# A change to a kernel

A Trainium2 kernel in raw Bass. Each change is traced through the code before it is run; then its result is given, and at the end why.

## The inputs

From the reference program:

~~~python
D_MODEL = 1024
BATCH = 1
SEQ = 128
DEPTH = 2
DEC_BATCH = 1
DEC_SEQ = 512
PAST_LEN = 128
GRID_W = 64
Q_BLOCK = 128
EPS = 1e-6
ROPE_THETA = 10000.0
H_A = 4
DH_A = 32
H_B = 4
DH_B = 64
WIN_R = 8
WIN_C = 16
H_C = 4
Q_LORA = 256
KV_LORA = 128
NOPE_C = 32
ROPE_C = 32
DV_C = 64
CONV_CH = 256
CONV_K = 31
N_BRANCH = 4
N_GROUPS = 4
EXPERTS_PER_GROUP = 4
N_EXPERTS = 16
TOP_K = 2
D_EXPERT = 256
A_QK = H_A * 2 * DH_A
A_V = H_A * 2 * DH_A
B_W = H_B * DH_B
IN_SIZES = (A_QK, A_QK, A_V, B_W, B_W, B_W, Q_LORA, KV_LORA, ROPE_C, 2 * CONV_CH)
IN_COLS = 2 * A_QK + A_V + 3 * B_W + Q_LORA + KV_LORA + ROPE_C + 2 * CONV_CH
kernel_name = 'hybrid_diffusion_prefix_step'
~~~

The reference program's inputs, by name, type and shape:

~~~text
x_prompt: float32 [1, 128, 1024]
x_sample: float32 [1, 512, 1024]
cache_a_k: float32 [1, 2, 128, 4, 64]
cache_a_v: float32 [1, 2, 128, 4, 64]
cache_b_k: float32 [1, 2, 128, 4, 64]
cache_b_v: float32 [1, 2, 128, 4, 64]
cache_c_kv: float32 [1, 2, 128, 128]
cache_c_krope: float32 [1, 2, 128, 32]
c: float32 [1, 1024]
c_ctx: float32 [1024]
norm1_g: float32 [2, 1024]
norm2_g: float32 [2, 1024]
w_ada: float32 [2, 1024, 6144]
b_ada: float32 [2, 6144]
w_in: float32 [2, 1024, 2464]
a_lambda: float32 [2, 4, 32]
a_subln_g: float32 [2, 64]
a_wo: float32 [2, 256, 1024]
b_rpb: float32 [2, 4, 15, 31]
b_wo: float32 [2, 256, 1024]
c_q_norm_g: float32 [2, 256]
c_kv_norm_g: float32 [2, 128]
c_wuq: float32 [2, 256, 256]
c_wukv: float32 [2, 128, 384]
c_wo: float32 [2, 256, 1024]
d_conv_w: float32 [2, 31, 256]
d_conv_b: float32 [2, 256]
d_ln_g: float32 [2, 256]
d_ln_b: float32 [2, 256]
d_wo: float32 [2, 256, 1024]
w_gate: float32 [2, 1024, 4096]
b_gate: float32 [2, 4096]
w_out: float32 [2, 1024, 1024]
moe_w_group: float32 [2, 1024, 4]
moe_b_group: float32 [2, 4]
moe_w_expert: float32 [2, 1024, 16]
moe_b_expert: float32 [2, 16]
moe_w1: float32 [2, 16, 1024, 512]
moe_w2: float32 [2, 16, 256, 1024]
final_norm_g: float32 [1024]
~~~

## The kernel

This version passes the check below. Parts that the changes do not touch are left out, as marked.

~~~python
import math
from contextlib import ExitStack
import concourse.bass as bass
import numpy as np
from concourse import mybir
F32 = mybir.dt.float32
F16 = mybir.dt.float16
BF16 = mybir.dt.bfloat16
I32 = mybir.dt.int32
ALU = mybir.AluOpType
ACT = mybir.ActivationFunctionType
AX_X = mybir.AxisListType.X
ds = bass.ds
P = 128
LAYERS = 2
D = 1024
KC = D // P
CTX, LAT = 128, 512
TOK = CTX + LAT
# ... lines 20 to 31 left out
ADA_UNITS = 6 * D // 256
ADA_SLOTS = 4
ADA_POOL = 1024
IN_UNITS = 10
WO_UNITS = 4
GATE_UNITS = 16
OUT_UNITS = 4
V_IN = 0
V_WO = V_IN + IN_UNITS
V_GATE = V_WO + WO_UNITS
V_OUT = V_GATE + GATE_UNITS
V_ALL = V_OUT + OUT_UNITS
# ... lines 44 to 52 left out
    def __init__(self, sem, per_layer, before=0):
        self.sem, self.per_layer, self.before = sem, per_layer, before
    def __call__(self, layer, n):
        return self.sem, layer * self.per_layer + (self.before + n)
def build(nc, t):
    ctx = ExitStack()
    with ctx:
        def sb(name, shape, dt=F32):
            return ctx.enter_context(nc.sbuf_tensor(name, shape, dt))
        def sig(name, per_layer=0, before=0):
            return Signal(ctx.enter_context(nc.semaphore(name)), per_layer, before)
        xT = sb("xT", [P, KC, TOK])
# ... lines 65 to 68 left out
        whi = [sb(f"whi{j}", [P, 2048], F16) for j in range(2)]
        wlo = [sb(f"wlo{j}", [P, 2048], F16) for j in range(2)]
# ... lines 71 to 77 left out
        ones = sb("ones", [P, P])
# ... lines 79 to 92 left out
        schi = sb("schi", [P, KC, 2], F16)
        sclo = sb("sclo", [P, KC, 2], F16)
        ada = sb("ada", [P, 6 * KC, 2])
# ... lines 96 to 111 left out
        PS = ctx.enter_context(nc.psum_tensor("PS", [P, 4, 1024], F32))
        proj = arena[:, 0:TILES * TOKCOLS].rearrange("p (t n) -> p t n", t=TILES)
        AR = TILES * TOKCOLS * 2
# ... lines 115 to 128 left out
        mhi = ab[:, AR + 16384:AR + 21504].rearrange("p (c k) -> p c k", c=KC)
        mlo = ab[:, AR + 21504:AR + 26624].rearrange("p (c k) -> p c k", c=KC)
# ... lines 131 to 141 left out
        awf = [arena[:, 2048 * n:2048 * (n + 1)] for n in range(ADA_SLOTS)]
        apt = [arena[:, 8192 + 1024 * n:8192 + 1024 * (n + 1)].bitcast(F16) for n in range(2 * ADA_SLOTS)]
        awhi, awlo = apt[0:ADA_SLOTS], apt[ADA_SLOTS:]
        xtok = arena[:, 16384:16384 + TILES * D].rearrange("p (t n) -> p t n", t=TILES)
        ytok = arena[:, 0:TILES * D].rearrange("p (t n) -> p t n", t=TILES)
        xsq = scratch[:, 0:1280].rearrange("p (s n) -> p s n", s=2)
        xsq1 = arena[:, 21792:23072].rearrange("p (s n) -> p s n", s=2)
# ... lines 149 to 196 left out
        iota, before = rk[:, 0:P], rk[:, P:2 * P]
# ... lines 198 to 206 left out
        def pr(pair):
            return PS[:, pair, 384:1024]
        SEG = [(0, CTX), (CTX, TOK)]
# ... lines 210 to 216 left out
        w_lo = sig("w_lo", V_ALL, 1)
        wo_lo = sig("wo_lo", WO_UNITS, 1)
        a_in = [sig(f"a_in{n}", ADA_UNITS // ADA_SLOTS * 16) for n in range(ADA_SLOTS)]
        a_hi = sig("a_hi", ADA_UNITS)
        a_lo = sig("a_lo", ADA_UNITS, 1)
        a_lo_dve = sig("a_lo_dve", ADA_UNITS, 1)
        ada_used = sig("ada_used", ADA_UNITS, ADA_SLOTS)
# ... lines 224 to 240 left out
        sq_ready = sig("sq_ready", 16)
        sq_used = sig("sq_used", 16)
# ... lines 243 to 304 left out
        b_done = sig("b_done", 32)
        m_used = sig("m_used", 32, 2)
        m_ready = sig("m_ready", 8)
# ... lines 308 to 314 stand in the diff
        rexp_ready = sig("rexp_ready", 1)
        htk_ready = sig("htk_ready", 8)
        rows_out = sig("rows_out", 16)
# ... lines 318 to 345 left out
        def passes(pe, out, st_hi, st_lo, mv_hi, mv_lo, first, last):
            for n, (st, mv) in enumerate(((st_hi, mv_hi), (st_hi, mv_lo), (st_lo, mv_hi))):
                ins = pe.matmul(out, st, mv, start=first and n == 0, stop=last and n == 2)
            return ins
        def passes640(pe, pair, st_hi, st_lo, mv_hi, mv_lo, first, last):
            for n, (st, mv) in enumerate(((st_hi, mv_hi), (st_hi, mv_lo), (st_lo, mv_hi))):
                for a, b in SEG:
                    ins = pe.matmul(pr(pair)[:, a:b], st, mv[:, a:b], start=first and n == 0, stop=last and n == 2)
            return ins
        def ran_before(eng):
            b, ran = (eng.value_load(loopi[0:1, n:n + 1], min_val=0, max_val=LAYERS * (PAIRS + 1)) for n in (0, 2))
# ... lines 357 to 369 left out
        def _(sp):
            for dst, src in ((ident, t["k_ident"]),
# ... lines 372 to 376 left out
                sp.dma_start(dst[:] if not isinstance(dst, bass.AP) else dst, src).then_inc(consts_in.sem, 16)
            with sp.Fori(0, LAYERS) as l:
                def free(v):
                    sp.wait_ge(*w_lo(l, v - 1))
                def wcols(w, off, n=256):
                    return w[ds(l, 1), :, off:off + n].rearrange("o (k p) n -> p (o k) n", p=P)
                def ada_load(u, j):
                    sp.dma_start(awf[j].rearrange("p (k n) -> p k n", k=KC),
                                 t["w_ada"][ds(l, 1), :, ds(u * 256, 256)]
                                 .rearrange("o (k p) n -> p (o k) n", p=P)).then_inc(a_in[j].sem, 16)
# ... lines 387 to 416 left out
                with sp.Fori(0, ADA_UNITS // ADA_SLOTS - 1) as i:
                    for j in range(ADA_SLOTS):
                        sp.wait_ge(started.sem, 1)
                        sp.wait_ge(*a_lo(l, i * ADA_SLOTS + (j + 1)))
                        sp.wait_ge(*a_lo_dve(l, i * ADA_SLOTS + (j + 1)))
                        ada_load(i * ADA_SLOTS + (ADA_SLOTS + j), j)
                for u in range(IN_UNITS):
# ... lines 424 to 426 left out
                    if u == 0:
                        sp.dma_start(tie[:, :], t["k_tie"]).then_inc(cache_in.sem, 16)
                        sp.wait_ge(*ada_used(l, ADA_UNITS - 1))
# ... lines 430 to 467 left out
                with sp.Fori(0, KC // 2) as d2:
                    for b in range(4):
                        sp.wait_ge(*w_lo(l, d2 * 4 + (V_GATE + b - 1)))
# ... lines 471 to 473 left out
                with sp.Fori(0, 2) as i:
                    for j in range(2):
                        sp.wait_ge(*w_lo(l, i * 2 + (V_OUT + j - 1)))
# ... lines 477 to 490 left out
                sp.wait_ge(*w_lo(l, V_ALL))
                sp.wait_ge(*y_done(l, 8))
                for j in range(2):
                    for q in range(3):
                        load(slice(j, j + 1), j, q)
# ... lines 496 to 500 left out
                with sp.Fori(0, m) as i:
# ... lines 502 to 509 left out
            sp.wait_ge(*own_out(LAYERS - 1, 6 * 16))
# ... lines 511 to 516 left out
        def _(pe):
            pe.wait_ge(*consts_in(0, 7 * 16))
            for tile in range(TILES):
                if tile == 4:
                    pe.wait_ge(*x_even(0, 1))
                for k in range(KC):
                    ins = pe.transpose(PS[:, tile % 4, k * P:(k + 1) * P], xtok[:, tile, k * P:(k + 1) * P], ident[:, :])
                ins.then_inc(xt_done.sem, 1)
            pe.wait_ge(*x_odd(0, 1))
# ... lines 526 to 539 stand in the diff
                    pe.transpose(bank(6)[:, 104 + 32 * c:104 + 32 * c + CONV_K], cwrow[:, c * P:(c + 1) * P],
                                 ident[0:CONV_K, 0:CONV_K])
                pe.transpose(bank(6)[0:31, 168:228], rprow[:, :], ident[0:60, 0:60]).then_inc(par_t.sem, 1)
                pe.wait_ge(*rp_ready(l, 1))
                for g in range(8):
                    if g >= 4:
                        pe.wait_ge(*bias_ready(l, g - 3))
                    for kl in range(8):
                        kc = 8 * g + kl
                        for part in range(3):
# ... lines 550 to 566 stand in the diff
                        for k in range(KC):
                            if u == 0 and c == 0:
                                pe.wait_ge(*h_ready(l, k + 1))
                            w = slice(k * 256 + c * P, k * 256 + (c + 1) * P)
                            ins = passes640(pe, 2 * u + c, whi[u][:, w], wlo[u][:, w], hhi[:, k, :], hlo[:, k, :],
                                            k == 0, k == KC - 1)
                        ins.then_inc(du_done.sem, 1)
                for u in range(2, IN_UNITS):
                    n = 256 if u < IN_UNITS - 1 else 160
                    pe.wait_ge(*w_lo(l, V_IN + u + 1))
                    for tile in range(TILES):
                        g = (u - 2) * TILES + tile
                        if g == LN_MEAN:
                            pe.wait_ge(*proj_ready(l, g - 2))
                            pe.wait_ge(*cv_ready(l, 1))
                            for (a, b), z0 in zip(SEG, (0, CTX + PAD)):
                                for c in range(2):
                                    ins = pe.matmul(pr(0)[:, a:b], ones[:, :], zacc[:, c, z0:z0 + b - a],
                                                    start=c == 0, stop=c == 1)
                            ins.then_inc(mu_done.sem, 1)
                        if g == LN_VAR:
                            for c in range(2):
                                pe.wait_ge(*zsq_ready(l, c + 1))
                                for a, b in SEG:
                                    ins = pe.matmul(pr(1)[:, a:b], ones[:, :], zsg[:, c, a:b], start=c == 0, stop=c == 1)
# ... lines 592 to 600 left out
                        for k in range(KC):
                            ins = passes(pe, bank(g % 8, n), hhi[:, k, tile * P:(tile + 1) * P],
                                         hlo[:, k, tile * P:(tile + 1) * P], whi[u % 2][:, k * n:(k + 1) * n],
                                         wlo[u % 2][:, k * n:(k + 1) * n], k == 0, k == KC - 1)
# ... lines 605 to 654 left out
                def score(ti, tile, m):
# ... lines 656 to 662 left out
                    for a, b in SEG if tile else SEG[:1]:
                        k = (slice(lo, lo + n), c, slice(a, b) if tile else slice(TOK, TOK + P))
                        ins = passes(pe, pr(m % 2)[:, a:b], qThi[q], qTlo[q], kThi[k], kTlo[k], True, True)
                    ins.then_inc(s_done.sem, 1)
                def turn(ti, tile, hd):
# ... lines 668 to 676 left out
                    for c in range(TILES if tile else 1):
                        ins = pe.transpose(pr(2)[:, c * P:(c + 1) * P], src[:, c * P:(c + 1) * P], ident[:, :])
                    ins.then_inc(pt_done.sem, 1)
                def values(ti, tile, hd):
# ... lines 681 to 684 left out
                    for c, kt in enumerate(kts):
                        ins = passes(pe, bank(6 + hd % 2, 64), pthi[:, hd % 2, c * P:(c + 1) * P],
# ... lines 687 to 689 left out
                for g in range(-1, HEADS_ALL + 4):
# ... lines 691 to 693 left out
                    if head(g - 4) and head(g - 4)[2] == HDS - 1:
# ... lines 695 to 698 left out
                        for c in range(6):
                            ins = pe.transpose(PS[:, 2, c * P:(c + 1) * P], otok[:, ti % 2, c * P:(c + 1) * P], ident[:, :])
# ... lines 701 to 705 left out
                with pe.Fori(0, KC // 2) as d2:
# ... lines 707 to 709 left out
                    for b in range(4):
                        pe.wait_ge(*w_lo(l, d2 * 4 + (V_GATE + b + 1)))
                        bhi = [oThi[:, 2 * b + k, :] if b < 3 else zhi[:, k, :] for k in range(2)]
                        blo = [oTlo[:, 2 * b + k, :] if b < 3 else zlo[:, k, :] for k in range(2)]
                        for c in range(2):
                            pe.wait_ge(*m_used(l, d2 * 8 + (2 * b + c - 1)))
                            for k in range(2):
                                w = ds(d2 * 256 + c * P, P)
                                ins = passes640(pe, 2 + c, wohi[:, b, k, w], wolo[:, b, k, w], bhi[k], blo[k],
                                                k == 0, k == 1)
                            ins.then_inc(b_done.sem, 1)
                            pe.wait_ge(*g_ready(l, d2 * 8 + (2 * b + c - 1)))
                            for k in range(KC):
                                w = slice(k * 256 + c * P, k * 256 + (c + 1) * P)
# ... lines 724 to 741 stand in the diff
                        ins = pe.matmul(pr(3)[0:20, a:b], wr[:, k, :], hf[:, k % 2, a:b], start=k == 0, stop=k == KC - 1)
                    if k >= 2:
                        pe.wait_ge(*htk_ready(l, k - 1))
                    for tile in range(TILES):
                        ins = pe.transpose(pr(k % 2)[:, tile * P:(tile + 1) * P], hf[:, k % 2, tile * P:(tile + 1) * P],
# ... lines 747 to 756 left out
                pe.matmul(bank(4)[:, 256:336], ones[:, :], cum.rearrange("p t e -> p (t e)"), start=True, stop=True
# ... lines 758 to 768 left out
                def turn_rows(c, j, ci, first=False):
# ... lines 770 to 772 left out
                    for k in range(KC):
                        ins = pe.transpose(PS[:, 0, k * P:(k + 1) * P], xg[j][:, k * P:(k + 1) * P], ident[:, :])
                    ins.then_inc(ht_done.sem, 1)
                def gate_up(c, j, first=False):
# ... lines 777 to 779 left out
                    for k in range(KC):
                        if k % 4 == 0:
                            pe.wait_ge(mw_lo.sem, b * 4 + (c * 2 + (k // 4 + 1)))
                        w = slice((k % 4) * 512, (k % 4) * 512 + 512)
                        ins = passes(pe, bank(2 + j), hshi[j][:, k, :], hslo[j][:, k, :], mwhi[3 * j + k // 4][:, w],
# ... lines 785 to 793 left out
                def down(c, j, first=False):
# ... lines 795 to 798 left out
                    for half in range(2):
                        for k in range(2):
                            w = slice(k * D + 512 * half, k * D + 512 * half + 512)
                            ins = passes(pe, bank(6 + half), athi[j][:, k, :], atlo[j][:, k, :], mwhi[3 * j + 2][:, w],
# ... lines 803 to 808 left out
                with pe.Fori(0, m) as i:
# ... lines 810 to 816 left out
                for tile in range(TILES):
                    pe.wait_ge(*comb_ready(l, tile + 1))
                    if tile >= 2:
                        pe.wait_ge(*x2_ready(l, tile - 1))
                    for k in range(KC):
                        ins = pe.transpose(PS[:, tile % 2, k * P:(k + 1) * P], ybuf[tile % 2][:, k * P:(k + 1) * P],
# ... lines 823 to 829 stand in the diff
                    pe.wait_ge(*fin_out(0, k - 1))
                for tile in range(TILES):
                    ins = pe.transpose(pr(k % 2)[:, tile * P:(tile + 1) * P], tmp[:, k % 2, tile * P:(tile + 1) * P],
# ... lines 833 to 835 left out
        def _(act):
            for tile in (0, 2, 4):
                act.wait_ge(*xt_done(0, tile + 1))
                ins = act.copy(xT[:, :, tile * P:(tile + 1) * P], PS[:, tile % 4, :].rearrange("p (k n) -> p k n", k=KC))
                ins.then_inc(x_even.sem, 1)
            act.wait_ge(*cond_t(0, 1))
            act.activation(scf[:, :, :], PS[:, 1, 0:2 * KC].rearrange("p (s k) -> p k s", s=2), ACT.Silu
                           ).then_inc(cond_f.sem, 1)
# ... lines 844 to 854 stand in the diff
                for k in range(KC):
                    act.wait_ge(*tmp_ready(l, KC * n + k + 1))
                    if k >= 2:
                        act.wait_ge(*(hf_used if n else h_ready)(l, k - 1))
                    for s, (a, b) in enumerate(SEG):
                        ins = act.activation(hf[:, k % 2, a:b], tmp[:, k % 2, a:b], ACT.Identity,
                                             bias=ada[:, 24 * n + k, s:s + 1])
                    ins.then_inc(hf_ready.sem, 1)
            with act.Fori(0, LAYERS) as l:
                def high(v, j, dst=None, n=2048):
                    act.wait_ge(w_in[j].sem, l * (V_ALL // 2 * 16) + (v // 2 + 1) * 16)
                    act.copy(whi[j][:, 0:n] if dst is None else dst, wf[j][:, 0:n]).then_inc(w_hi.sem, 1)
# ... lines 867 to 883 stand in the diff
                modulate(l, 0)
                act.wait_ge(*du_done(l, 2))
                high(V_IN + 2, 0)
                for c in range(2):
                    act.wait_ge(*du_done(l, 3 + c))
                    act.activation(zsg[:, c, :], pr(2 + c), ACT.Sigmoid).then_inc(sig_ready.sem, 1)
                high(V_IN + 3, 1)
                for u in range(2, IN_UNITS):
                    n = 256 if u < IN_UNITS - 1 else 160
                    for tile in range(TILES):
                        g = (u - 2) * TILES + tile
                        if g == LN_VAR - 1:
                            for c in range(2):
                                act.wait_ge(*zc_ready(l, c + 1))
                                act.activation(zsg[:, c, :], zc[:, c, :], ACT.Square).then_inc(zsq_ready.sem, 1)
# ... lines 899 to 907 left out
                        act.copy(proj[:, tile, 256 * (u - 2):256 * (u - 2) + n], bank(g % 8, n)
# ... lines 909 to 913 left out
                for br, col in enumerate((C_AV, C_BV)):
                    act.copy(vhi[:, 1:5, 256 * br:256 * br + 256], proj[:, 1:5, col:col + 256])
                    act.copy(vhi[:, 5, 256 * br:256 * br + 256], proj[:, 0, col:col + 256])
                act.copy(vhi[:, 0, 0:512], cache[:, 512:1024]).then_inc(v_hi.sem, 1)
# ... lines 918 to 920 left out
                def cols(n):
                    kt = 0 if n == TILES else keytile(n)
                    return slice(kt * P, (kt + 1) * P)
                def turned(n, br, src, ready):
                    tk = slice(n * P, (n + 1) * P)
                    act.mul(qThi[:, 2 * br:2 * br + 2, tk], src[:, 0:256].rearrange("p (c n) -> p c n", c=2), SCALE[br])
                    act.copy(kThi[:, 2 * br:2 * br + 2, cols(n)], src[:, 256:512].rearrange("p (c n) -> p c n", c=2)
                             ).then_inc(ready.sem, 1)
                for n in range(TILES + 2):
                    own = n < TILES
                    if n <= TILES:
# ... lines 932 to 935 left out
                        act.copy(cThi[:, lo:384], bank(0)[:, lo:384]).then_inc(cT_hi.sem, 1)
# ... lines 937 to 940 left out
                    elif n == TILES:
                        act.wait_ge(*ab_t(l, 11))
                        act.copy(kThi[:, 0:4, cols(n)], bank(6).rearrange("p (c n) -> p c n", c=4)
# ... lines 944 to 951 left out
                    if n <= TILES:
# ... lines 953 to 960 left out
                        act.copy(qk[:, :, 32:64], krope.rearrange("p (o n) -> p o n", o=1).to_broadcast([P, 4, 32]))
                        act.copy(vhi[:, kt, 512:768].rearrange("p (h n) -> p h n", h=4), kv[:, :, 32:96]
                                 ).then_inc(qkc_raw.sem, 1)
                for g in range(0, HEADS_ALL + 4):
                    if head(g):
                        ti, tile, hd, ms = head(g)
                        nk = TOK if tile else P
                        for m in ms:
# ... lines 969 to 976 left out
                            act.activation(ex[:, m % 4, 0:nk], pr(m % 2)[:, 0:nk], ACT.Exp,
# ... lines 978 to 990 left out
                    if head(g - 4) and head(g - 4)[2] == HDS - 1:
# ... lines 992 to 995 left out
                        act.copy(oThi[:, :, tile * P:(tile + 1) * P], PS[:, 2, 0:768].rearrange("p (c n) -> p c n", c=6)
                                 ).then_inc(ot_hi.sem, 1)
                    if head(g - 1):
# ... lines 999 to 1003 left out
                        act.copy(pthi[:, hd % 2, 0:nk], pr(2)[:, 0:nk]).then_inc(pt_hi.sem, 1)
# ... lines 1005 to 1008 left out
                with act.Fori(0, KC // 2) as d2:
                    for b in range(4):
                        for c in range(2):
                            act.wait_ge(*g_done(l, d2 * 8 + (2 * b + c + 1)))
                            act.wait_ge(*m_used(l, d2 * 8 + (2 * b + c - 1)))
                            act.activation(sg[:, c, :], pr(c), ACT.Sigmoid,
                                           bias=pcol[:, ds(d2 * 2 + (PC_BG + 8 * b + c), 1)]).then_inc(g_ready.sem, 1)
                        high_at(d2, V_GATE + 2 + b, b % 2, 4)
                    for c in range(2):
                        act.wait_ge(*m_ready(l, d2 * 2 + (c + 1)))
                        act.copy(mhi[:, ds(d2 * 2 + c, 1), :].rearrange("p o n -> p (o n)"), macc[:, c, :]
                                 ).then_inc(m_hi.sem, 1)
# ... lines 1021 to 1028 stand in the diff
                b, ran, done = ran_before(act)
                def part_high(c, j, ci, q, first=False):
                    act.wait_ge(m_in[3 * j + q].sem, b * 16 + (ci * 16 + 16))
                    if not first:
                        act.wait_ge((my_done if q == 2 else mgu_done).sem, done + (c - 1))
                    act.copy(mwhi[3 * j + q], mwf[3 * j + q]).then_inc(mw_hi.sem, 1)
# ... lines 1035 to 1042 left out
                def rows_high(c, j, first=False):
# ... lines 1044 to 1046 left out
                    act.copy(hshi[j], PS[:, 0, :].rearrange("p (k n) -> p k n", k=KC)).then_inc(hs_hi.sem, 1)
# ... lines 1048 to 1058 left out
                def rows_back(c, j, par, row):
# ... lines 1060 to 1062 left out
                    act.copy(ybuf[j], PS[:, 3, :]).then_inc(my_ready.sem, 1)
# ... lines 1064 to 1070 left out
                with act.Fori(0, m) as i:
                    for n in range(2):
# ... lines 1073 to 1076 left out
                        rows_high(i * 2 + (2 + n), n)
                        rows_back(i * 2 + n, n, (ran if n else b) * 16 + (i * 16 + 16), i * (2 * P) + n * P)
                        part_high(i * 2 + (2 + n), n, i + 1, 2)
# ... lines 1080 to 1086 stand in the diff
                         ).then_inc(fin_out.sem, 1)
        @block.gpsimd
        def _(pool):
            with pool.Fori(0, LAYERS) as l:
                def low(count, j, dst=None, n=2048):
                    pool.wait_ge(w_hi.sem, count)
                    hi = (whi[j] if dst is None else dst[0])[:, 0:n]
                    lo = (wlo[j] if dst is None else dst[1])[:, 0:n]
                    pool.tensor_tensor(lo, wf[j][:, 0:n], hi, ALU.subtract).then_inc(w_lo.sem, 1)
                with pool.Fori(0, ADA_UNITS // ADA_SLOTS) as i:
                    for j in range(ADA_SLOTS):
                        pool.wait_ge(*a_hi(l, i * ADA_SLOTS + (j + 1)))
                        pool.tensor_tensor(awlo[j][:, 0:ADA_POOL], awf[j][:, 0:ADA_POOL], awhi[j][:, 0:ADA_POOL], ALU.subtract
                                           ).then_inc(a_lo.sem, 1)
# ... lines 1101 to 1120 left out
                with pool.Fori(0, (V_ALL - V_GATE) // 2) as i:
# ... lines 1122 to 1127 left out
                def gather(c, j):
                    pool.tensor_tensor(idxi[:, j:j + 1], idxall[:, ds(c, 1)] if not isinstance(c, int) else
# ... lines 1130 to 1134 left out
                def part_low(c, j):
                    pool.wait_ge(mw_hi.sem, b * 6 + (c * 3 + 3))
                    pool.tensor_tensor(mwlo[3 * j + 2], mwf[3 * j + 2], mwhi[3 * j + 2], ALU.subtract
# ... lines 1138 to 1153 left out
                with pool.Fori(0, m) as i:
# ... lines 1155 to 1173 left out
        def _(dve):
            dve.memset(ones[:, :], 1.0).then_inc(set_ready.sem, 1)
            dve.wait_ge(*consts_in(0, 7 * 16))
            dve.tensor_copy(band[:, :], bandf[:, :]).then_inc(set_ready.sem, 1)
            for s in (w_lo, wo_lo, a_lo, a_lo_dve, pt_ready, ot_ready, mgu_done, msilu_ready, mact_ready, at_done, at_hi, at_ready,
                      my_done, my_ready):
                dve.nop().then_inc(s.sem, 1)
            for s in y_out:
                dve.nop().then_inc(s.sem, 16)
            dve.nop().then_inc(ada_used.sem, ADA_SLOTS)
# ... lines 1184 to 1190 stand in the diff
            dve.memset(loopf[:, 0:1], 0.0)
            dve.memset(loopf[:, 1:2], -1.0)
            dve.memset(loopf[:, 2:3], 1.0)
            for tile in (1, 3):
                dve.wait_ge(*xt_done(0, tile + 1))
                dve.tensor_copy(xT[:, :, tile * P:(tile + 1) * P], PS[:, tile, :].rearrange("p (k n) -> p k n", k=KC)
                                ).then_inc(x_odd.sem, 1)
            dve.wait_ge(*cond_f(0, 2))
            dve.tensor_tensor(sclo[:, :, :], scf[:, :, :], schi[:, :, :], ALU.subtract)
            dve.tensor_copy(gfin[:, :], PS[:, 1, 2 * KC:3 * KC]).then_inc(cond_ready.sem, 1)
            def root(l, n):
                dve.wait_ge(*sq_used(l, KC * (n + 1)))
                dve.tensor_scalar(rsb[:, :], pr(2), 1.0 / D, EPS, ALU.mult, ALU.add).then_inc(var_ready.sem, 1)
# ... lines 1204 to 1206 left out
            def norm(l, n):
                def scaled(k):
                    if k >= 2:
                        dve.wait_ge(*hf_ready(l, KC * n + k - 1))
                    for s, (a, b) in enumerate(SEG):
                        ins = dve.scalar_tensor_tensor(out=tmp[:, k % 2, a:b], in0=xT[:, k, a:b],
# ... lines 1213 to 1216 left out
                for k in range(KC):
                    if k + 1 < KC:
                        scaled(k + 1)
                    if n:
                        dve.wait_ge(*hf_used(l, k + 1))
                        dve.tensor_copy(htok[:, :, k * P:(k + 1) * P], pr(k % 2).rearrange("p (t n) -> p t n", t=TILES)
# ... lines 1223 to 1227 left out
                    dve.tensor_tensor(hlo[:, k, :], hf[:, k % 2, :], hhi[:, k, :], ALU.subtract
# ... lines 1229 to 1231 left out
            with dve.Fori(0, LAYERS) as l:
# ... lines 1233 to 1235 left out
                dve.tensor_tensor(lamt[:, 71:72], loopf[:, 2:3], loopf[:, 1:2], ALU.add)
                dve.drain()
                dve.tensor_copy(loopf[:, 0:1], lamt[:, 70:71])
# ... lines 1239 to 1244 stand in the diff
                dve.tensor_copy(rpf[:, :], bank(6)[0:31, 168:228]).then_inc(par_ready.sem, 1)
                dve.drain()
                dve.tensor_copy(rp[:, 0, :], rpf[:, :])
                dve.drain()
                dve.tensor_tensor(rpd[:, :], rpf[:, :], rp[:, 0, :], ALU.subtract)
# ... lines 1250 to 1252 left out
                dve.tensor_tensor(rpf[:, :], rpd[:, :], rp[:, 1, :], ALU.subtract)
# ... lines 1254 to 1263 left out
                dve.tensor_tensor(wulo[:, :], wuf[:, :], wuhi[:, :], ALU.subtract).then_inc(wu_ready.sem, 1)
                dve.wait_ge(*lam_exp(l, 1))
                dve.tensor_tensor(lamt[:, 68:69], lamt[:, 67:68], lamt[:, 66:67], ALU.subtract)
                dve.drain()
                dve.tensor_tensor(lamt[:, 69:70], lamt[:, 68:69], lamc[:, 0:1], ALU.subtract)
                nlam = lamt[:, 69:70]
                for g in range(8):
                    dve.wait_ge(*band_done(l, g + 1))
                    for half in range(2):
                        ps = slice(64 * half, 64 * half + 64)
                        src = bank(g % 4, 480)[ps, :].rearrange("p (k h r) -> p h r k", k=8, h=4)
                        m = maskb[ps, 8 * g:8 * g + 8].rearrange("p (a b k) -> p a b k", a=1, b=1)
                        ins = dve.tensor_tensor(bias[ps, :, :, 8 * g:8 * g + 8], src[:, :, 1 - half:15 - half, :],
# ... lines 1277 to 1287 stand in the diff
                dve.drain()
                for n, g in enumerate((PC_G1, PC_G2)):
                    ins = dve.scalar_tensor_tensor(out=gs[:, n, :, :], in0=ada[:, 24 * n + 8:24 * n + 16, :], scalar=1.0,
# ... lines 1291 to 1298 left out
                for c in range(2):
                    dve.wait_ge(*sig_ready(l, c + 1))
                    for (a, b), z0 in zip(SEG, (PAD, 2 * PAD)):
                        ins = dve.tensor_tensor(zpad[:, c, z0 + a:z0 + b], pr(c)[:, a:b], zsg[:, c, a:b], ALU.mult)
# ... lines 1303 to 1316 left out
                dve.tensor_scalar(rsb[:, :], pr(0), 1.0 / CONV_CH, None, ALU.mult)
                dve.drain()
                for c in range(2):
                    for (a, b), z0 in zip(SEG, (0, PAD)):
                        ins = dve.tensor_tensor(zc[:, c, a:b], zacc[:, c, z0 + a:z0 + b], rsb[:, a:b], ALU.subtract)
# ... lines 1322 to 1324 left out
                dve.tensor_scalar(rsb[:, :], pr(1), 1.0 / CONV_CH, EPS, ALU.mult, ALU.add).then_inc(zvar_ready.sem, 1)
# ... lines 1326 to 1335 left out
                ins = dve.tensor_tensor(zlo[:, :, :], zs[:, :, :], zhi[:, :, :], ALU.subtract).then_inc(z_split.sem, 1)
# ... lines 1337 to 1375 left out
                def turned(n, br, src, ready):
# ... lines 1377 to 1380 left out
                    dve.tensor_tensor(kTlo[:, b2, cols(n)], src[:, 256:512].rearrange("p (c n) -> p c n", c=2),
                                      kThi[:, b2, cols(n)], ALU.subtract).then_inc(ready.sem, 1)
# ... lines 1383 to 1397 left out
                for n in range(TILES + 2):
# ... lines 1399 to 1408 left out
                    elif n == TILES:
                        dve.wait_ge(*ab_hi(l, 11))
                        dve.tensor_tensor(kTlo[:, 0:4, cols(n)], bank(6).rearrange("p (c n) -> p c n", c=4),
                                          kThi[:, 0:4, cols(n)], ALU.subtract).then_inc(ab_ready.sem, 1)
                    if n:
# ... lines 1414 to 1416 left out
                        else:
                            dve.tensor_tensor(kTlo[:, 4:6, cols(n - 1)], bank(3)[:, 256:512].rearrange("p (c n) -> p c n", c=2),
                                              kThi[:, 4:6, cols(n - 1)], ALU.subtract).then_inc(c_ready.sem, 1)
                    if n <= TILES:
# ... lines 1421 to 1429 left out
                        else:
                            dve.nop().then_inc(qkc_ready.sem, 1)
                    if n + 1 < TILES:
                        normed(n + 1)
                    elif n + 1 == TILES:
                        dve.nop().then_inc(cn_ready.sem, 1)
                for g in range(-1, HEADS_ALL + 4):
# ... lines 1437 to 1454 left out
                    if head(g - 4) and head(g - 4)[2] == HDS - 1:
# ... lines 1456 to 1459 left out
                        dve.tensor_tensor(oTlo[:, :, tile * P:(tile + 1) * P],
                                          PS[:, 2, 0:768].rearrange("p (c n) -> p c n", c=6),
                                          oThi[:, :, tile * P:(tile + 1) * P], ALU.subtract).then_inc(ot_ready.sem, 1)
# ... lines 1463 to 1499 left out
                for b in range(WO_UNITS):
                    dve.wait_ge(w_hi.sem, l * V_ALL + (V_WO + b + 1))
                    whole = [w[:, b, :, :].rearrange("p k n -> p (k n)") for w in (wohi, wolo)]
                    dve.tensor_tensor(whole[1][:, 640:2048], wf[b % 2][:, 640:2048], whole[0][:, 640:2048], ALU.subtract
                                      ).then_inc(wo_lo.sem, 1)
                with dve.Fori(0, KC // 2) as d2:
                    for b in range(4):
                        for c in range(2):
# ... lines 1508 to 1511 left out
                            dve.tensor_tensor(dst, pr(2 + c), sg[:, c, :], ALU.mult).then_inc(m_used.sem, 1)
# ... lines 1513 to 1517 left out
                    for c in range(2):
                        dve.wait_ge(*m_hi(l, d2 * 2 + (c + 1)))
                        dve.tensor_tensor(mlo[:, ds(d2 * 2 + c, 1), :].rearrange("p o n -> p (o n)"), macc[:, c, :],
                                          mhi[:, ds(d2 * 2 + c, 1), :].rearrange("p o n -> p (o n)"), ALU.subtract
# ... lines 1522 to 1537 stand in the diff
                dve.wait_ge(*base_ready(l, 1))
                b, ran, done = ran_before(dve)
                def part_low(c, j, q):
                    dve.wait_ge(mw_hi.sem, b * 6 + (c * 3 + (q + 1)))
                    dve.tensor_tensor(mwlo[3 * j + q], mwf[3 * j + q], mwhi[3 * j + q], ALU.subtract).then_inc(mw_lo.sem, 1)
                dve.drain()
                dve.wait_ge(*hf_used(l, KC))
                dve.tensor_scalar(lgT, pr(3)[0:20, :], rbias[:, 0:1], None, ALU.add).then_inc(lg_ready.sem, 1)
# ... lines 1546 to 1565 left out
                dve.tensor_tensor(ex5[:, :, 0:4], lg, col(0, T4), ALU.subtract)
# ... lines 1567 to 1577 left out
                dve.tensor_tensor(ex5[:, :, 4], rcol[:, 2, :], rcol[:, 1, :], ALU.subtract).then_inc(rmax_ready.sem, 1)
# ... lines 1579 to 1696 left out
                for tile in range(TILES):
# ... lines 1698 to 1707 left out
                    xk = xT[:, :, tile * P:(tile + 1) * P]
# ... lines 1709 to 1771 left out
~~~

## The check

Each version is built for the chip and then run in the instruction-level simulator with its race detector on. The run must end, and the outputs must be finite and agree with the reference within bounds. A version can fail by a data race, a semaphore race, a deadlock, NaN or inf, wrong values, a read of memory that it has not written, or a refusal by the build. The simulator fills memory that was never written with NaN and refuses most reads of bytes that still belong to an earlier tile. The race detector takes semaphore waits and drains, with what follows from them, as order. Queue order serves between TensorE's matmuls and transposes, except in the row-tile case below; on another engine it does not order a compute instruction's write after an earlier compute instruction's read, whatever the distance. It also counts as data races, when nothing orders them, two engines on one PSUM bank and 32-partition quadrant, reads included; two matmuls from different row tiles of one tiling mode into one bank and quadrant; and two Pool instructions in which different Q7 cores both read or both write the same 16 partitions, the cores being counted from each operand's start partition. A wait on an engine's compute instruction covers its earlier compute instructions. Most reads of SBUF or PSUM bytes last written under another tensor's name are refused, padding included.

## Change 1, to the kernel above

~~~diff
--- before.py
+++ after.py
@@ -308,7 +308,7 @@
         m_hi = sig("m_hi", 8)
         m_split = sig("m_split", 8)
         y_done = sig("y_done", 8)
-        x1_ready = sig("x1_ready", 8, 4)
+        x1_ready = sig("x1_ready", 8, 2)
         lg_ready = sig("lg_ready", 1)
         lgt_done = sig("lgt_done", 1)
         rmax_ready = sig("rmax_ready", 1)
@@ -526,14 +526,27 @@
             pe.transpose(PS[:, 1, 0:3 * KC], crow[:, :], ident[0:3 * KC, 0:3 * KC]).then_inc(cond_t.sem, 1)
             pe.wait_ge(*set_ready(0, 2))
             pe.wait_ge(*cond_ready(0, 1))
-            def sums(l, n):
-                for k in range(KC):
-                    pe.wait_ge(*sq_ready(l, KC * n + k + 1))
-                    for a, b in SEG:
-                        ins = pe.matmul(pr(2)[:, a:b], ones[:, :], (xsq if n else xsq1)[:, k % 2, a:b], start=k == 0, stop=k == KC - 1)
-                    ins.then_inc(sq_used.sem, 1)
+            def sum_up(l, n, k):
+                pe.wait_ge(*sq_ready(l, KC * n + k + 1))
+                for a, b in SEG:
+                    ins = pe.matmul(pr(2)[:, a:b], ones[:, :], (xsq if n else xsq1)[:, k % 2, a:b], start=k == 0,
+                                    stop=k == KC - 1)
+                ins.then_inc(sq_used.sem, 1)
             with pe.Fori(0, LAYERS) as l:
                 pe.wait_ge(*x2_ready(l, 0))
+                def adaln(u, j):
+                    pe.wait_ge(*a_lo(l, u + 1))
+                    pe.wait_ge(*a_lo_dve(l, u + 1))
+                    for c in range(2):
+                        for k in range(KC):
+                            w = slice(k * 256 + c * P, k * 256 + (c + 1) * P)
+                            o = 512 + 4 * u + 2 * c
+                            out = PS[:, 3, o:o + 2] if isinstance(u, int) else PS[:, 3, ds(u * 4 + (512 + 2 * c), 2)]
+                            ins = passes(pe, out, awhi[j][:, w], awlo[j][:, w], schi[:, k, :], sclo[:, k, :],
+                                         k == 0, k == KC - 1)
+                    ins.then_inc(ada_used.sem, 1)
+                for j in range(ADA_SLOTS):
+                    adaln(j, j)
                 pe.wait_ge(*params_in(l, 21 * 16))
                 pe.transpose(bank(6)[:, 0:PC_N], prow[:, :], ident[0:PC_N, 0:PC_N])
                 for c in range(2):
@@ -550,17 +563,11 @@
                             ins = pe.matmul(bank(g % 4)[:, kl * 60:(kl + 1) * 60], band[:, 79 - kc:207 - kc],
                                             rp[:, part, :], start=part == 0, stop=part == 2)
                     ins.then_inc(band_done.sem, 1)
-                sums(l, 0)
-                with pe.Fori(0, ADA_UNITS // ADA_SLOTS) as i:
+                for k in range(KC):
+                    sum_up(l, 0, k)
+                with pe.Fori(0, ADA_UNITS // ADA_SLOTS - 1) as i:
                     for j in range(ADA_SLOTS):
-                        pe.wait_ge(*a_lo(l, i * ADA_SLOTS + (j + 1)))
-                        pe.wait_ge(*a_lo_dve(l, i * ADA_SLOTS + (j + 1)))
-                        for c in range(2):
-                            for k in range(KC):
-                                w = slice(k * 256 + c * P, k * 256 + (c + 1) * P)
-                                ins = passes(pe, PS[:, 3, ds(i * (4 * ADA_SLOTS) + (512 + 4 * j + 2 * c), 2)], awhi[j][:, w],
-                                             awlo[j][:, w], schi[:, k, :], sclo[:, k, :], k == 0, k == KC - 1)
-                        ins.then_inc(ada_used.sem, 1)
+                        adaln(i * ADA_SLOTS + (ADA_SLOTS + j), j)
                 for u in range(2):
                     pe.wait_ge(*w_lo(l, V_IN + u + 1))
                     for c in range(2):
@@ -724,18 +731,20 @@
                                 ins = passes640(pe, c, whi[b % 2][:, w], wlo[b % 2][:, w], hhi[:, k, :], hlo[:, k, :],
                                                 k == 0, k == KC - 1)
                             ins.then_inc(g_done.sem, 1)
-                with pe.Fori(0, 2) as i:
-                    pe.wait_ge(*m_split(l, KC))
-                    for j in range(2):
-                        pe.wait_ge(*w_lo(l, i * 2 + (V_OUT + j + 1)))
-                        for c in range(2):
-                            pe.wait_ge(x1_ready.sem, l * 8 + i * 4 + (2 * j + c + 1))
-                            for k in range(KC):
-                                w = slice(k * 256 + c * P, k * 256 + (c + 1) * P)
-                                ins = passes640(pe, 2 * j + c, whi[j][:, w], wlo[j][:, w], mhi[:, k, :], mlo[:, k, :],
-                                                k == 0, k == KC - 1)
-                            ins.then_inc(y_done.sem, 1)
-                sums(l, 1)
+                pe.wait_ge(*m_split(l, KC))
+                for u in range(OUT_UNITS):
+                    pe.wait_ge(*w_lo(l, V_OUT + u + 1))
+                    for c in range(2):
+                        d = 2 * u + c
+                        pe.wait_ge(*x1_ready(l, d - 1))
+                        for k in range(KC):
+                            w = slice(k * 256 + c * P, k * 256 + (c + 1) * P)
+                            ins = passes640(pe, c, whi[u % 2][:, w], wlo[u % 2][:, w], mhi[:, k, :], mlo[:, k, :],
+                                            k == 0, k == KC - 1)
+                        ins.then_inc(y_done.sem, 1)
+                        if d:
+                            sum_up(l, 1, d - 1)
+                sum_up(l, 1, KC - 1)
                 for k in range(KC):
                     pe.wait_ge(*hf_ready(l, KC + k + 1))
                     for a, b in SEG:
@@ -823,7 +832,8 @@
                                            ident[:, :])
                     ins.then_inc(yt_done.sem, 1)
             pe.wait_ge(*x2_ready(LAYERS - 1, TILES))
-            sums(LAYERS, 0)
+            for k in range(KC):
+                sum_up(LAYERS, 0, k)
             for k in range(KC):
                 pe.wait_ge(*fin_ready(0, k + 1))
                 if k >= 2:
@@ -844,11 +854,13 @@
             act.wait_ge(*cond_f(0, 1))
             act.copy(schi[:, :, :], scf[:, :, :]).then_inc(cond_f.sem, 1)
             act.wait_ge(*x_odd(0, 2))
-            def squares(l, n):
-                for k in range(KC):
-                    if k >= 2:
-                        act.wait_ge(*sq_used(l, KC * n + k - 1))
-                    act.activation((xsq if n else xsq1)[:, k % 2, :], xT[:, k, :], ACT.Square).then_inc(sq_ready.sem, 1)
+            def square(l, n, k):
+                if n:
+                    act.wait_ge(*x1_ready(l, k + 1))
+                if k >= 2:
+                    act.wait_ge(*sq_used(l, KC * n + k - 1))
+                act.activation((xsq if n else xsq1)[:, k % 2, :], xT[:, k, :], ACT.Square).then_inc(sq_ready.sem, 1)
+            def stds(l, n):
                 act.wait_ge(*var_ready(l, n + 1))
                 act.activation(rsb[:, :], rsb[:, :], ACT.Sqrt).then_inc(std_ready.sem, 1)
             def modulate(l, n):
@@ -867,17 +879,23 @@
                 def high_at(i, v, j, step=2):
                     act.wait_ge(w_in[j].sem, l * (V_ALL // 2 * 16) + i * (8 * step) + (v // 2 + 1) * 16)
                     act.copy(whi[j][:, :], wf[j][:, :]).then_inc(w_hi.sem, 1)
+                def ada_high(u, loaded, j):
+                    act.wait_ge(*ada_used(l, u + (1 - ADA_SLOTS)))
+                    act.wait_ge(*a_in[j](l, loaded))
+                    act.copy(awhi[j], awf[j]).then_inc(a_hi.sem, 1)
+                for j in range(ADA_SLOTS):
+                    ada_high(j, 16, j)
                 act.wait_ge(*params_in(l, 21 * 16))
                 act.copy(wuhi[:, :], wuf[:, :]).then_inc(wu_hi.sem, 1)
                 act.wait_ge(*lam_sum(l, 1))
                 act.activation(lamt[:, 66:68], lamt[:, 64:66], ACT.Exp).then_inc(lam_exp.sem, 1)
                 act.wait_ge(*x2_ready(l, 0))
-                squares(l, 0)
-                with act.Fori(0, ADA_UNITS // ADA_SLOTS) as i:
+                for k in range(KC):
+                    square(l, 0, k)
+                stds(l, 0)
+                with act.Fori(0, ADA_UNITS // ADA_SLOTS - 1) as i:
                     for j in range(ADA_SLOTS):
-                        act.wait_ge(*ada_used(l, i * ADA_SLOTS + (j + 1 - ADA_SLOTS)))
-                        act.wait_ge(*a_in[j](l, i * 16 + 16))
-                        act.copy(awhi[j], awf[j]).then_inc(a_hi.sem, 1)
+                        ada_high(i * ADA_SLOTS + (ADA_SLOTS + j), i * 16 + 32, j)
                 act.wait_ge(*ada_ready(l, 1))
                 for u in range(2):
                     high(V_IN + u, u)
@@ -1021,8 +1039,9 @@
                 for j in range(2):
                     act.wait_ge(*y_done(l, 2 * j + 2))
                     high(V_OUT + 2 + j, j)
-                act.wait_ge(*x1_ready(l, 8))
-                squares(l, 1)
+                    for k in range(3 * j, 3 + 5 * j):
+                        square(l, 1, k)
+                stds(l, 1)
                 modulate(l, 1)
                 act.wait_ge(started.sem, 1)
                 act.wait_ge(*base_ready(l, 1))
@@ -1080,7 +1099,9 @@
                         act_high(c, j)
                 rows_back(m * 2, 0, b * 16 + (m * 16 + 16), m * (2 * P))
             act.wait_ge(*x2_ready(LAYERS - 1, TILES))
-            squares(LAYERS, 0)
+            for k in range(KC):
+                square(LAYERS, 0, k)
+            stds(LAYERS, 0)
             for k in range(KC):
                 act.wait_ge(*fin_t(0, k + 1))
                 act.copy(ytok[:, :, k * P:(k + 1) * P], pr(k % 2).rearrange("p (t n) -> p t n", t=TILES)
@@ -1184,7 +1205,7 @@
             dve.nop().then_inc(comb_ready.sem, TILES)
             dve.nop().then_inc(g_ready.sem, 2)
             dve.nop().then_inc(m_used.sem, 2)
-            dve.nop().then_inc(x1_ready.sem, 4)
+            dve.nop().then_inc(x1_ready.sem, 2)
             dve.nop().then_inc(x2_ready.sem, 1)
             dve.nop().then_inc(started.sem, 1)
             dve.memset(zero1[:, :], 0).then_inc(set_ready.sem, 1)
@@ -1239,6 +1260,12 @@
                 dve.tensor_copy(loopf[:, 2:3], lamt[:, 71:72])
                 dve.tensor_copy(loopi[:, 0:1], lamt[:, 70:71])
                 dve.tensor_copy(loopi[:, 2:3], lamt[:, 71:72]).then_inc(base_ready.sem, 1)
+                def ada_low(u, j):
+                    dve.wait_ge(*a_hi(l, u + 1))
+                    dve.tensor_tensor(awlo[j][:, ADA_POOL:2048], awf[j][:, ADA_POOL:2048], awhi[j][:, ADA_POOL:2048],
+                                      ALU.subtract).then_inc(a_lo_dve.sem, 1)
+                for j in range(ADA_SLOTS):
+                    ada_low(j, j)
                 dve.wait_ge(*par_t(l, 1))
                 dve.tensor_copy(pcol[:, :], bank(6)[:, 0:PC_N])
                 dve.tensor_copy(cw[:, :, :], bank(6)[:, 104:168].rearrange("p (c n) -> p c n", c=2)[:, :, 0:CONV_K])
@@ -1277,11 +1304,9 @@
                                                 bc(m, [64, 4, 14, 8]), ALU.add)
                     ins.then_inc(bias_ready.sem, 1)
                 root(l, 0)
-                with dve.Fori(0, ADA_UNITS // ADA_SLOTS) as i:
+                with dve.Fori(0, ADA_UNITS // ADA_SLOTS - 1) as i:
                     for j in range(ADA_SLOTS):
-                        dve.wait_ge(*a_hi(l, i * ADA_SLOTS + (j + 1)))
-                        dve.tensor_tensor(awlo[j][:, ADA_POOL:2048], awf[j][:, ADA_POOL:2048], awhi[j][:, ADA_POOL:2048],
-                                          ALU.subtract).then_inc(a_lo_dve.sem, 1)
+                        ada_low(i * ADA_SLOTS + (ADA_SLOTS + j), j)
                 dve.wait_ge(*ada_used(l, ADA_UNITS))
                 dve.tensor_tensor(ada[:, :, :], PS[:, 3, 512:608].rearrange("p (k s) -> p k s", s=2),
                                   bc(pcol[:, PC_ADA:PC_G1].rearrange("p (k o) -> p k o", o=1), [P, 48, 2]), ALU.add)
@@ -1522,16 +1547,14 @@
                                           ).then_inc(m_split.sem, 1)
                 def residual(k, pair, gate, ready):
                     for s, (a, b) in enumerate(SEG):
-                        xk = xT[:, ds(k, 1), a:b].rearrange("p o n -> p (o n)")
+                        xk = xT[:, k, a:b]
                         ins = dve.scalar_tensor_tensor(out=xk, in0=pr(pair)[:, a:b],
-                                                       scalar=ada[:, ds(k + gate, 1), s:s + 1].rearrange("p o n -> p (o n)"),
+                                                       scalar=ada[:, k + gate, s:s + 1],
                                                        in1=xk, op0=ALU.mult, op1=ALU.add)
                     ins.then_inc(ready.sem, 1)
-                with dve.Fori(0, 2) as i:
-                    for c in range(4):
-                        dve.wait_ge(*y_done(l, i * 4 + (c + 1)))
-                        residual(i * 4 + c, c, 16, x1_ready)
-                dve.wait_ge(*x1_ready(l, 8))
+                for k in range(KC):
+                    dve.wait_ge(*y_done(l, k + 1))
+                    residual(k, k % 2, 16, x1_ready)
                 root(l, 1)
                 norm(l, 1)
                 dve.wait_ge(started.sem, 1)
~~~

### Trace

1. The diff, in order.
 - `x1_ready` offset goes 4 to 2.
 - PE: `sums` becomes `sum_up`. `adaln` is factored out, units 0..3 move to the layer's start, and the loop has 5 trips. It touches bank 7, `awhi/awlo`, `a_lo`, `a_lo_dve` and `ada_used`.
 - PE output projection: unrolled, pairs 0 and 1 only, with `sum_up(l, 1, d - 1)` in between writing pr(2).
 - ACT: `square` and `stds` are split, and `ada_high` runs early for units 0..3.
 - ACT: squares are interleaved with `high(V_OUT + 2 + j, j)`. The final squares are written as a loop over `square`, then `stds`.
 - DVE: the `x1_ready` priming is 2, `ada_low` is early for 4 units, and the residual uses plain indices and pair `k % 2`. The wait `x1_ready(l, 8)` is removed.

2. Counts of x1_ready. The nop gives 2 and each layer adds 8. `Signal` gives l*8+2+n. PE at d=0 waits l*8+1, at d=2 l*8+3, at d=7 l*8+8. At d=2 in layer 0 the value 3 means residual 0 is complete, which is the reader of pair 0. At d=7, value 8 means six residuals, so residual 5, the reader of pair 1, is done. ACT at k waits l*8+3+k, which is residual k. Definition and priming agree.

3. Are pairs 0, 1 and 2 free at d=0? `pe.wait_ge(*m_split(l, KC))` follows the DVE `mlo` writes. Those follow `m_used` multiplications reading pr(2+c) and `sg`. The `sg` values follow the ACT sigmoid reads of pr(0) and pr(1). All earlier readers are therefore covered, pr(2) included.

4. Bank conflicts. pr(pair) is columns 384:1024, hence banks 0-1, 2-3 and 4-5 for pairs 0, 1, 2. During d=1, PE writes banks 2-3 and DVE residual 0 reads banks 0-1. During `sum_up(0)`, PE writes banks 4-5 while DVE reads only banks 0-3. The sum over eight steps has `start=k == 0`; the interleaved matmuls' starts clear bits only in their own banks (the Trainium skill's PSUM page: the zero region is the bank holding the output). The partial sums in banks 4-5 survive. `root` reads pr(2) after `sq_used(l, 16)`, the end of the group.

5. Do the interleaved queues cycle? ACT j=0: y_done 2, high of V_OUT+2, squares 0, 1, 2 (range 0..2). Square 2 needs residual 2, hence y_done 3, hence weights unit 2, already put in `whi[0]` by the preceding line. It also needs sq_used for square 0, which PE issues after d=1. PE then does d=2, sum 1, d=3, sum 2. ACT j=1: y_done 4 comes with d=3, before sum 2. High of V_OUT+3 follows, then squares 3..7 (range 3..7). PE d=4 needs residual 2; sum 3 needs square 3. d=6 needs unit 3, raised before square 3. Square 7 needs y_done 8, and PE reaches d=7 after sum 5, which needs square 5. The last is `sum_up(l, 1, 7)`. No cycle.

6. Is `whi` overwritten while used? `high(V_OUT+2, 0)` follows y_done 2, so d=0 and 1 (u=0) are done. `high(V_OUT+3, 1)` follows y_done 4, u=1 done. Pool's wlo follows w_hi. Closed.

7. Squares buffer. `xsq` has two slots in scratch; k>=2 waits sq_used count 8+k-1, for k=2 the ninth, so slot 0's matmul is done. The first xsq write now follows residual 0 rather than residual 7. Residual 0 comes after all `mlo` and gate work on DVE, and ACT waits on it; the residuals touch xT, ada and PSUM only.

8. The DVE wait removed: does `norm` read xT unordered after the residual writes? `root(l, 1)` waits sq_used 16, which follows square 7, which follows x1_ready for residual 7. That wait covers all residuals. The later PE transposes into pr(k%2) follow `hf_ready`, which follows norm. Closed.

9. Early AdaLN counts, 24 units. `ada_high(j, 16, j)` waits ada_used l*24+4+j-3: layer 0 gives 1..4 against a priming of 4, layer 1 gives 25..28 against 28 reached. Loop trip i=0: units 4..7, loaded 32; i=2: units 12..15, loaded 64; i=4: units 20..23, loaded 96. PE columns: u=3, c=1 gives 526:528; loop u=4 gives 528; u=23, c=1 gives 606:608. DVE reads 512:608. DVE and Pool wait a_hi u+1; Pool keeps its six trips of four.

10. Does bank 7 keep units 0..3? Between them and unit 4, PE writes bank 6 (parameter transposes), banks 0-3 (band) and banks 4-5 (sums). None is bank 7. DVE reads bank 6 meanwhile, a different bank. Nothing reads bank 7 until `ada_used(l, ADA_UNITS)`.

11. Is bank 7 free at the first write? Layer 0: tile 3's transpose used pair 3, DVE copies it, and `cond_ready` comes later on DVE, covering it and `sclo`. `schi` is covered through cond_f. Layer 1: PE waits `x2_ready(l, 0)`, count past all layer-0 tiles; the reader of pair 3 is ACT's `ybuf` copy from `PS[:, 3, :]`, ahead of the output rows that x2 consumes. The same copy spans bank 6, which the transposes wrote at this point before.

12. Start-up order. ACT raises a_hi 1..4 needing only SP's loads. DVE makes ada_low 0..3, then waits par_t. PE needs a_lo and a_lo_dve for 0..3, then does the transposes. SP's next loads wait a_lo and a_lo_dve only. No cycle in the printed lines.

13. Arena in layer 1. ACT now writes `awhi` (columns 8192 on), and Pool and DVE `awlo`, before ACT's `x2_ready(l, 0)`. Could an expert buffer there still be read by PE? ACT's gate is `a_in[j](l, 16)`, hence whatever SP waited for before loading `awf`. Those SP lines (387 to 416) and the expert buffers' places are left out. DVE's own early work follows its x2 work, but Pool and ACT do not. This stays an open exposure, with no printed line showing a fault. Layer 0 is clear: xtok starts at 16384 and `awlo` ends there.

14. Operands. `xT[:, k, a:b]` and `ada[:, k + gate, s:s + 1]` are the former views with integer k; [P,1] scalar and PSUM in0 alone are legal for VectorE. `gate` 16 gives columns 16..23.

15. Weighing. Counts, banks and queue orders close. The riskiest new access is the layer-1 early `awhi` write; its guard is `act.wait_ge(*a_in[j](l, loaded))`, resting on SP's unprinted wait. The forecast is a pass, with a data race as the remaining risk.

Verdict before the run: it passes the check (chance of passing: 77 in 100).

### Result

The version passed the check.

## Why change 1 passed

A near version deadlocked:

~~~text
DeadlockException: Deadlock detected!
simulate(): machine quiescent with 26 timeline(s) still parked — deadlock:
  core 0 I-10923: parked on SemWait { wait: SyncWait { sync_type: semaphore, id: 202, ant_name: Some("y_done"), wait_mode: sem_ge_reg, wait_value: None, wait_reg: Some("DVE_tmp_9408") }, receive_overhead_ns: 7 }
  core 0 I-11441: parked on SemWait { wait: SyncWait { sync_type: semaphore, id: 106, ant_name: Some("w_lo"), wait_mode: sem_ge_reg, wait_value: None, wait_reg: Some("SP_tmp_505") }, receive_overhead_ns: 0 }
[cut]
~~~

From that version to this one:

~~~diff
--- before.py
+++ after.py
@@ -855,11 +855,11 @@
             act.copy(schi[:, :, :], scf[:, :, :]).then_inc(cond_f.sem, 1)
             act.wait_ge(*x_odd(0, 2))
-            def squares(l, n):
-                for k in range(KC):
-                    if n:
-                        act.wait_ge(*x1_ready(l, k + 1))
-                    if k >= 2:
-                        act.wait_ge(*sq_used(l, KC * n + k - 1))
-                    act.activation((xsq if n else xsq1)[:, k % 2, :], xT[:, k, :], ACT.Square).then_inc(sq_ready.sem, 1)
+            def square(l, n, k):
+                if n:
+                    act.wait_ge(*x1_ready(l, k + 1))
+                if k >= 2:
+                    act.wait_ge(*sq_used(l, KC * n + k - 1))
+                act.activation((xsq if n else xsq1)[:, k % 2, :], xT[:, k, :], ACT.Square).then_inc(sq_ready.sem, 1)
+            def stds(l, n):
                 act.wait_ge(*var_ready(l, n + 1))
                 act.activation(rsb[:, :], rsb[:, :], ACT.Sqrt).then_inc(std_ready.sem, 1)
@@ -891,5 +891,7 @@
                 act.activation(lamt[:, 66:68], lamt[:, 64:66], ACT.Exp).then_inc(lam_exp.sem, 1)
                 act.wait_ge(*x2_ready(l, 0))
-                squares(l, 0)
+                for k in range(KC):
+                    square(l, 0, k)
+                stds(l, 0)
                 with act.Fori(0, ADA_UNITS // ADA_SLOTS - 1) as i:
                     for j in range(ADA_SLOTS):
@@ -1038,5 +1040,7 @@
                     act.wait_ge(*y_done(l, 2 * j + 2))
                     high(V_OUT + 2 + j, j)
-                squares(l, 1)
+                    for k in range(3 * j, 3 + 5 * j):
+                        square(l, 1, k)
+                stds(l, 1)
                 modulate(l, 1)
                 act.wait_ge(started.sem, 1)
@@ -1096,5 +1100,7 @@
                 rows_back(m * 2, 0, b * 16 + (m * 16 + 16), m * (2 * P))
             act.wait_ge(*x2_ready(LAYERS - 1, TILES))
-            squares(LAYERS, 0)
+            for k in range(KC):
+                square(LAYERS, 0, k)
+            stds(LAYERS, 0)
             for k in range(KC):
                 act.wait_ge(*fin_t(0, k + 1))
~~~

The risk lay in three queues that now wait on each other in the output projection. PE runs `sum_up(l, 1, d - 1)` between projections, so after d=1 it waits for `sq_ready` of square 0. ACT must still split weight units 2 and 3 for PE.

In the near version ACT did both `high(V_OUT + 2 + j, j)` calls before `squares(l, 1)`. The second followed a wait for `y_done` 4 of the layer. PE had raised 2 and stood at `sum_up(l, 1, 0)`, whose square ACT had not issued: a cycle. The message fits: a DVE-register wait on `y_done` (likely residual 2, wanting 3) and an SP wait on `w_lo` (likely a weight reload) are parked. The ACT and PE waits are not in the printed part, so that pair is read from the code.

Here `for k in range(3 * j, 3 + 5 * j)` puts squares 0, 1, 2 between the two calls. Square 0 frees PE for d=2, square 1 frees it for d=3, which raises `y_done` 4; square 2 needs residual 2, which d=2 supplies. Then squares 3 to 7 follow unit 3. The rule comes from the code: an in-order queue must issue what its partner needs to reach a count before it waits for that count.

The trace in hindsight. Step 5 decided it, by walking the PE and ACT queues together; its `y_done` and square counts recompute correctly. One link in it is false: `y_done` 3 comes from d=2, which uses weight unit 1 (`u = 1`, `whi[1]`), not unit 2. Unit 2 in `whi[0]` is first needed at d=4, so the conclusion stands.

Step 12 has two false words. It says `a_hi` 1..4 come "needing only SP's loads", but `ada_high` also waits `ada_used`, at 1 to 4 in layer 0, met by the DVE nop of `ADA_SLOTS`. It says SP's next loads wait "a_lo and a_lo_dve only", but `sp.wait_ge(started.sem, 1)` stands there too, met by a DVE nop.

Steps 3 and 11 lean partly on left-out lines, and step 13 wholly on SP's unprinted guard. The pass settles step 13's doubt for the simulator's check only; the chip is not run.

To carry over. When partial sums are interleaved into a matmul sequence, walk both queues item by item: each square PE needs before its next projection must be issued on ACT before ACT waits for that projection.
